# A change to a kernel

A Trainium2 kernel in raw Bass. Each change is traced through the code before it is run; then its result is given, and at the end why.

## The inputs

From the reference program:

~~~python
D_MODEL = 1024
BATCH = 1
SEQ = 1024
DEPTH = 1
DEC_BATCH = 8
DEC_SEQ = 1
PAST_LEN = 1024
PAGE_SIZE = 128
N_META = 16
D_RWKV = D_MODEL // 2
RWKV_HEAD = 64
H_RWKV = D_RWKV // RWKV_HEAD
LORA_DECAY = 64
LORA_A = 64
LORA_GATE = 128
D_FOX = D_MODEL // 2
FOX_HEAD = 64
H_FOX = D_FOX // FOX_HEAD
D_FF = 4 * D_MODEL
Q_BLOCK = 128
D_SHIFT = 3 * D_RWKV + LORA_DECAY + LORA_A + LORA_GATE
D_FOX_IN = 3 * D_FOX + H_FOX
D_GATES = 2 * D_MODEL
D_IN = D_SHIFT + D_FOX_IN + D_GATES
RMS_EPS = 1e-6
GN_EPS = 64e-5
kernel_name = 'rwkv7_fox_gated_hybrid_step'
~~~

The reference program's inputs, by name, type and shape:

~~~text
x_prompt: float32 [1, 1024, 1024]
x_sample: float32 [8, 1, 1024]
state_shift: float32 [1, 8, 1792]
state_wkv: float32 [1, 8, 8, 64, 64]
cache_k: float32 [1, 80, 128, 8, 64]
cache_v: float32 [1, 80, 128, 8, 64]
cache_logf: float32 [1, 80, 128, 8]
page_table: int32 [8, 8]
meta_tokens: float32 [16, 1024]
norm_mix: float32 [1, 1024]
w_in: float32 [1, 1024, 5384]
mu_shift: float32 [1, 1792]
w0: float32 [1, 512]
w_decay_up: float32 [1, 64, 512]
a0: float32 [1, 512]
w_a_up: float32 [1, 64, 512]
w_g_up: float32 [1, 128, 512]
k_k: float32 [1, 512]
k_a: float32 [1, 512]
r_k: float32 [1, 8, 64]
ln_x_w: float32 [1, 512]
ln_x_b: float32 [1, 512]
b_forget: float32 [1, 8]
w_br_rwkv: float32 [1, 512, 1024]
w_br_fox: float32 [1, 512, 1024]
w_out: float32 [1, 1024, 1024]
norm_ffn: float32 [1, 1024]
w_ffn_up: float32 [1, 1024, 4096]
w_ffn_down: float32 [1, 4096, 1024]
norm_final: float32 [1024]
~~~

## The kernel

This version passes the check below. Parts that the changes do not touch are left out, as marked.

~~~python
from contextlib import ExitStack
import numpy as np
import concourse.bass as bass
from concourse import mybir
from concourse.alu_op_type import AluOpType as ALU
F32 = mybir.dt.float32
F32R = mybir.dt.float32r
I32 = mybir.dt.int32
ACT = mybir.ActivationFunctionType
AX = mybir.AxisListType
P = 128
D = 1024
KT = D // P
T_META, SEQ, DEC = 16, 1024, 8
TP = T_META + SEQ
TS = TP + DEC
TT = 1050
NG, G = 3, TT // 3
C = 104
NC = TP // C
HD = 64
NH = 8
# ... lines 23 to 33 left out
N_LV = 7
# ... lines 35 to 38 left out
PV_RW, PV_FOX, PV_GATE, PV_BR, PV_OUT, PV_FF = 7, 6, 8, 8, 4, 32
V_FOX0 = PV_RW
V_GATE0 = V_FOX0 + PV_FOX
V_BR0 = V_GATE0 + PV_GATE
# ... lines 43 to 45 left out
PV_FILL = PV_FOX + PV_GATE
C_FOX = PV_FOX
NS = 6
SB_COLS = 56904
class Order:
    def __init__(self, eng, sem):
        self.eng, self.sem, self.base, self.n = eng, sem, 0, 0
# ... lines 53 to 56 left out
    def enter(self, i, per, first=0):
        self.outer, self.per = self.base + self.n, per
# ... lines 59 to 62 left out
class Steps:
    def __init__(self, sem, names):
        self.sem, self.names, self.next = sem, names, 0
    def after(self, c, name):
        return c * len(self.names) + (self.names.index(name) + 2)
    def before(self, c):
        return c * len(self.names) + 1
# ... lines 70 to 73 left out
def build(nc, A):
    with ExitStack() as ctx:
        def sem(name):
            return ctx.enter_context(nc.semaphore(name))
# ... lines 78 to 80 left out
        PS = ctx.enter_context(nc.psum_tensor("ps", [P, 8, 512], F32))
# ... lines 82 to 84 left out
        cneg_dram = nc.dram_tensor("cneg_dram", [NH, TP], F32, kind="Internal").ap()
# ... lines 86 to 91 left out
        def keep_tensor(name, *dims):
# ... lines 93 to 104 left out
        lfT = keep_tensor("log_forget", TT)
        ht_at = placed
        HT = keep_tensor("normed", KT, TT)
# ... lines 108 to 122 left out
        class Region:
            def __init__(self, at, n):
                self.at, self.end = at, at + n
            def take(self, *dims):
                n = 1
                for d in dims:
                    n *= d
                v = view(self.at, *dims)
                self.at += n
                assert self.at <= self.end, (self.at, self.end)
                return v
# ... lines 134 to 138 left out
        ar_end = SB_COLS - HP * TT - 8 * HP * DEC
# ... lines 140 to 150 left out
        unit_done = sem("unit_done")
        evac = [sem("evac0"), sem("evac1")]
        act_order, dve_order = sem("act_order"), sem("dve_order")
        out_stored, kv_stored, sh_stored = sem("out_stored"), sem("kv_stored"), sem("sh_stored")
        sp_stored = sem("sp_stored")
# ... lines 156 to 192 left out
        def pe_unit_split(pe, v, s, x, ready=None, of=BRO, nk=KT):
# ... lines 194 to 206 left out
            last.then_inc(unit_done, 1)
        def act_split(act, v, s, of=BRO):
            act.wait_ge(w_in[s], 16 * (v + 1))
            if not isinstance(v, int) or v > 0:
                act.wait_ge(unit_done, 2 * v + s - 1)
            act.copy(of[0][s][0], W[:, s]).then_inc(w_hi[s], 1)
        def dve_split(dve, v, s, of=BRO):
# ... lines 214 to 217 left out
        def pe_norm(pe, n, groups=range(NG)):
# ... lines 219 to 240 left out
        def dve_add_square(dve, n, k, slot):
# ... lines 242 to 245 left out
            dve.tensor_tensor(sqsum, sqsum, sq[:, slot], ALU.add).then_inc(sq_added, 1)
# ... lines 247 to 255 left out
        class Filler:
            def __init__(self, pe, v, ns=0, first=None):
                self.pe, self.v, self.ns, self.first = pe, v, ns, first
                late = [*range(NS, KT), *range(NS)] if ns or first else range(KT)
                self.left = [(s, g, i, k) for s in range(2) for g in range(NG) for i, k in enumerate(late)]
            def run(self, n=None):
                for s, g, i, k in self.left[:n]:
                    m = NG * s + g
                    at = slice(g * G, (g + 1) * G)
                    if i == 0:
                        if g == 0 and self.ns:
                            self.pe.wait_ge(wf_done[s], self.v - V_FOX0)
                        elif g == 0:
                            self.pe.wait_ge(w_in[s], 16 * self.v + 16)
                        self.pe.wait_ge(sub_read, 2 * NG * self.v + (m + 1 - 2 * NG * V_FOX0))
                    if m == 0 and self.first is not None and k < NS:
                        self.pe.wait_ge(self.first, k + 1)
                    out, w = PS[:, 6 + m % 2, 0:G], W[:, s, k * P:(k + 1) * P]
                    if k < self.ns:
                        wl_ = WL[:, s, k * P:(k + 1) * P]
                        self.pe.matmul(out, fill_w(s, k), HF[:, k, at], start=False, stop=False)
                        self.pe.matmul(out, fill_w(s, k), HL[:, k, at], start=False, stop=False)
                        last = self.pe.matmul(out, wl_, HF[:, k, at], start=False, stop=(i == KT - 1))
                    else:
                        last = self.pe.matmul(out, w, HT[:, k, at], start=(i == 0), stop=(i == KT - 1))
                    if i == KT - 1:
                        last.then_inc(unit_done if g == NG - 1 else sub_done, 1)
                self.left = self.left[n:] if n is not None else []
        def act_fill(act, v, m, dst):
            s, g = divmod(m, NG)
            if g == NG - 1:
                act.wait_ge(unit_done, 2 * v + (s + 1))
            else:
                act.wait_ge(sub_done, 4 * v + (2 * s + g + 1 - 4 * V_FOX0))
            act.copy(dst, PS[:, 6 + m % 2, 0:G]).then_inc(sub_read, 1)
        f_ready, f_read, lf_ready = sem("f_ready"), sem("f_read"), sem("lf_ready")
        cneg_stored, nc_in = sem("cneg_stored"), [sem("nc_in0"), sem("nc_in1")]
        vt_ready, vt_read = sem("vt_ready"), sem("vt_read")
# ... lines 294 to 298 left out
        HN = NC // 2
# ... lines 300 to 320 left out
        r_att = Region(ar, ar_end - ar)
# ... lines 322 to 325 left out
        lft = r_att.take(DEC, NH)
        hmr = r_att.take(HP, NH)
        da_row = r_att.take(16)
        da_col = r_att.take(16)
        da_po = r_att.take(DEC * NH)
        da_o = r_att.take(HP, DEC)
        r_att.take(16)
        da_p = r_att.take(4, P)
        da_dg = r_att.take(DEC * NH)
        assert r_att.at <= ar + 6 * HP * C
        da_pT = QX.rearrange("p a b c -> p (a b c)")[:, 0:4 * P].rearrange("p (g n) -> p g n", g=4)
        da_m = QX.rearrange("p a b c -> p (a b c)")[:, 4 * P:8 * P]
# ... lines 338 to 345 stand in the diff
            if u == 0:
                n_masks += 1
                masks_upto[0] = n_masks
            n_masks += a + 1 < HN
# ... lines 350 to 353 left out
            if a + 1 == HN and i + 1 < HP:
                masks_upto[u + 1] = max(n_masks, masks_first)
        r_mx = Region(r_att.at, 64)
        mx = r_mx.take(2, 2, 2, 4)
        rowsum = r_mx.take(2, 2, 2)
# ... lines 359 to 367 stand in the diff
        lfp_in = sem("lfp_in")
        da_ready = sem("da_ready")
# ... lines 370 to 372 left out
        slots = HT.rearrange("p a b -> p (a b)")
# ... lines 374 to 430 left out
        hf_at = -(-r_ch.at // 8) * 8
        HF = own("fill_high", hf_at, NS, TT, dtype=F32R)
        HL = own("fill_low", ht_at, KT, TT, dtype=F32R)
        wf_at = hf_at + -(-NS * TT // 8) * 8
        WF = [[(0, NS, own("w_fill0", wf_at, NS * P, dtype=F32R))],
              [(0, 4, own("w_fill1a", wg_at, 4 * P, dtype=F32R)),
               (4, NS, own("w_fill1b", wf_at + NS * P, (NS - 4) * P, dtype=F32R))]]
# ... lines 438 to 444 stand in the diff
            act.wait_ge(w_in[s], 16 * i + 16 * (V_FOX0 + 1))
            for k0, k1, t in WF[s]:
                last = act.copy(t, W[:, s, k0 * P:k1 * P])
            last.then_inc(wf_high[s], 1)
        def fill_split_low(dve, i, s):
            dve.wait_ge(wf_high[s], i)
            for k0, k1, t in WF[s]:
                last = dve.tensor_tensor(WL[:, s, k0 * P:k1 * P], W[:, s, k0 * P:k1 * P], t, ALU.subtract)
            last.then_inc(wf_done[s], 1)
# ... lines 454 to 463 left out
        ch_dve = Steps(sem("ch_dve"), [f"scan_{p}" for p in range(HP)] + ["lm", "r", "k", "b", "a", "nat_b", "nat_v"]
                       + [f"mask_{m}{i}" for i in range(2) for m in "kb"] + ["xt_init"]
                       + [f"x_{lv}_{q}_{t}" for lv in LEVELS
# ... lines 467 to 470 left out
        ch_pool = Steps(sem("ch_pool"), [f"bm_{lv}_{b}" for lv in range(N_LV - 1) for b in ("top", "low")] + ["bonus", "gate"])
        ds_pe, ds_act, ds_dve = sem("ds_pe"), sem("ds_act"), sem("ds_dve")
        ds_store, ds_load = sem("ds_store"), sem("ds_load")
        ds_y, ds_yb, ds_var = sem("ds_y"), sem("ds_yb"), sem("ds_var")
        o_pe, o_done = sem("o_pe"), sem("o_done")
# ... lines 476 to 489 stand in the diff
        r_m = Region(ar + KT * TT, 5 * TT + 2 * TT)
# ... lines 491 to 498 left out
        def _(sp):
            def load_w(v, s, wait=True):
                if wait:
                    sp.wait_ge(unit_done, 2 * v + s - 1)
                sp.dma_start(W[:, s, :], A["wu"][bass.ds(2 * v + s, 1), :, :].rearrange("o p n -> (o p) n")
                             if not isinstance(v, int) else A["wu"][2 * v + s]).then_inc(w_in[s], 16)
# ... lines 505 to 509 left out
            sp.dma_start(par, A["par"]).then_inc(par_in, 16)
            for k in range(KT):
                if k < 2:
                    load_w(0, k, wait=False)
                sp.dma_start(HT[:, k, :], A["xt"][:, k, :]).then_inc(x_in[k], 16)
            sp.dma_start(cst, A["cst"]).then_inc(consts_in, 16)
            sp.dma_start(wf, A["wf"]).then_inc(consts_in, 16)
            sp.dma_start(wl, A["wl"]).then_inc(consts_in, 16)
            sp.dma_start(wg, A["wg"]).then_inc(consts_in, 16)
            sp.dma_start(PT_SB[:, :], A["page_table"]).then_inc(ids_in, 16)
            sp.dma_start(sh_in, A["sh"]).then_inc(lora_in, 16)
            def keep_tile(kind, p, src):
                sp.dma_start(chunk_dram[:, kind, p, :], src[:, p, 0:TP]).then_inc(prep_stored, 16)
# ... lines 523 to 532 left out
            sp.dma_start(A["o_sh"], sh_out).then_inc(sh_stored, 16)
# ... lines 534 to 553 left out
            def load_bg(c):
                sp.wait_ge(ch_pool.sem, ch_pool.before(c))
# ... lines 556 to 569 left out
            def sp_gate(x, s):
                sp.wait_ge(sub_read, 2 * NG * x + (2 * NG * PV_FOX + NG * s + NG + 2))
# ... lines 572 to 577 left out
            for p in range(HP):
                sp.wait_ge(gt_read, NG * (p + 1))
                sp.dma_start(bg_dram[:, HP + p, :], GT[:, p, 0:TP]).then_inc(bg_stored, 16)
            for p in range(HP):
                sp.wait_ge(bon_made, p + 1)
                sp.dma_start(bg_dram[:, p, :], BON[:, p, 0:TP]).then_inc(bg_stored, 16)
# ... lines 584 to 591 left out
            sp_chunk(NC - 1, True, False, None)
            sp.wait_ge(ch_pe.sem, ch_pe.before(NC))
            sp.wait_ge(ch_dve.sem, ch_dve.before(NC))
            sp.dma_start(A["o_sp"], St).then_inc(sp_stored, 16)
            sp.dma_start(dS.rearrange("p b h k -> p (b h k)"), A["st"]).then_inc(ds_load, 16)
# ... lines 597 to 601 left out
            def spread(dst, kind):
                for e in range(2):
# ... lines 604 to 609 stand in the diff
                sp.dma_start(dV[e * HD:(e + 1) * HD],
# ... lines 611 to 623 stand in the diff
                  .then_inc(nc_in[i % 2], 16)
            sp.wait_ge(cneg_stored, 16)
            load_nc(0)
# ... lines 627 to 629 left out
                             dU[e * HD:(e + 1) * HD], allow_slow_non_contiguous=True).then_inc(ds_y, 16)
            sp.wait_ge(ds_y, 32)
# ... lines 632 to 638 stand in the diff
                return [[page_id(r + HP * s, pg) for pg in range(NPG)] for s in range(2)]
            def load_keys(pages, s):
                for pg, page in enumerate(pages[s]):
                    sp.dma_start(Kp[s][:, pg, :, :],
                                 A["kp"][bass.ds(page, 1), :, :, :].rearrange("o p h t -> (o p) h t"))\
                      .then_inc(kp_in[s], 16)
            def load_values(pages, s):
                for pg, page in enumerate(pages[s]):
                    sp.dma_start(Vp[s][:, pg, :],
                                 A["vp"][bass.ds(page, 1), :, :].rearrange("o p n -> (o p) n"))\
                      .then_inc(vp_in[s], 16)
            for r in range(HP):
                pages = pages_of(r)
# ... lines 652 to 657 stand in the diff
            for r in range(HP):
                pages = pages_of(r)
# ... lines 660 to 665 left out
                if r == 0:
                    sp.wait_ge(tt_done, tt_upto[6 * HN - 1])
                    load_nc(3)
# ... lines 669 to 673 left out
            def reload(v, s):
                sp.wait_ge(w_split[s], v + (PV_RW - V_BR0))
                load_w(v, s, wait=False)
            sp.wait_ge(out_stored, 16 * 2)
# ... lines 678 to 680 left out
            def x_tile(n):
                sp.dma_start(XT[:, n, :] if isinstance(n, int) else
                             XT[:, bass.ds(n, 1), :].rearrange("p o n -> p (o n)"),
                             A["xt"][:, n, :] if isinstance(n, int) else
                             A["xt"][:, bass.ds(n, 1), :].rearrange("p o n -> p (o n)")).then_inc(x_back, 16)
# ... lines 686 to 700 left out
            for g in range(NG):
                for j in range(KT // 2):
                    sp.wait_ge(out_made, KT * g + 2 * j + 2)
                    sp.dma_start(A["o_y"][:, 2 * j:2 * j + 2, g * G:(g + 1) * G],
                                 HT[:, 2 * j:2 * j + 2, g * G:(g + 1) * G]).then_inc(out_stored, 16)
            sp.wait_ge(kv_stored, 16)
            sp.wait_ge(sp_stored, 16)
            sp.wait_ge(out_stored, 16 * (2 + NG * KT // 2))
        @block.tensor
        def _(pe):
            def first_tile(k, s):
# ... lines 712 to 718 left out
                if k == KT - 1:
                    last.then_inc(unit_done, 1)
# ... lines 721 to 805 left out
            def pe_chunk(c):
# ... lines 807 to 833 left out
                pe.wait_ge(ch_act.sem, ch_act.before(c))
# ... lines 835 to 869 left out
                for lv in LEVELS[:-1]:
                    for q in range(2):
                        if q == 0:
                            pe.wait_ge(ch_pool.sem, ch_pool.after(c, f"bm_{lv}_low"))
                        if lv == 1:
                            wait(ch_act, f"x_{q}")
                        else:
                            wait(ch_dve, f"x_{lv - 1}_{q}_x")
# ... lines 878 to 881 left out
                    for q in range(2):
                        wait(ch_act, f"t1_{lv}_{q}")
                        if lv > 1:
                            wait(ch_dve, f"x_{lv - 1}_{q}_xt")
# ... lines 886 to 898 left out
                for q in range(2):
                    wait(ch_dve, f"x_{lv - 1}_{q}_x")
# ... lines 901 to 906 left out
                for q in range(2):
                    wait(ch_act, f"t1_{lv}_{q}")
                    wait(ch_dve, f"x_{lv - 1}_{q}_xl")
# ... lines 910 to 946 left out
                fill.run()
                if c == NC - 1:
                    y_back(c)
            for c in range(NC):
                pe_chunk(c)
            pe.wait_ge(ch_act.sem, ch_act.before(NC))
# ... lines 953 to 956 left out
            def pe_v(ts):
                for t in ts:
# ... lines 959 to 972 stand in the diff
                last = pe.transpose(PS[:, 2, p * DEC:(p + 1) * DEC], dYn[0:DEC, p * P:(p + 1) * P],
# ... lines 974 to 980 stand in the diff
            def pe_keys(r):
                if r == 0:
# ... lines 983 to 985 left out
                for hp in range(HP):
                    for half in range(2):
                        for s in range(2):
                            m = 32 * (2 * half + s)
                            last = pe.matmul(PS[m:m + 32, 7, :].rearrange("p (g t) -> p g t", g=4),
                                             QX[:, hp, r + HP * s], Kp[s][:, 4 * half:4 * half + 4, hp, :],
                                             start=(r == 0 and hp == 0), stop=False, skip_group_check=True)
# ... lines 993 to 1097 left out
            def values(u, x):
# ... lines 1099 to 1104 left out
                for qt, s0 in chains(u)[x:x + 1]:
                    at = (1 - x) * C
                    for b in range(qt + 1):
                        for e in range(2):
                            col = i * P + e * HD
                            last = pe.matmul(PS[e * HD:(e + 1) * HD, 6, at:at + C], vnat[0:C, b, col:col + HD],
                                             PTm[0:C, u % 2, e, s0 + b], start=(b == 0), stop=(b == qt),
                                             skip_group_check=True)
                if x == 1:
                    last.then_inc(pv_done, 1)
# ... lines 1115 to 1120 stand in the diff
                    scores(u + 2, 1)
# ... lines 1122 to 1134 left out
            pe_unit_split(pe, V_BR0, 0, YS, lambda k: pe.wait_ge(y_split, k + 1), of=BRO, nk=HP)
            pe.wait_ge(da_step, 11)
            pe_unit_split(pe, V_BR0, 1, FOXS, lambda k: pe.wait_ge(f_split, k + 1), of=BRO, nk=HP)
# ... lines 1138 to 1190 left out
            pe.wait_ge(w_split[1], PAIRS - PV_FILL)
            pe.wait_ge(evac[1], PAIRS - 1 - PV_FILL)
            pe_end(0, 0, KT)
            pe_end(1, 0, KT)
            pe.wait_ge(evac[0], PAIRS - PV_FILL)
# ... lines 1196 to 1201 left out
        def _(act):
# ... lines 1203 to 1233 left out
            act.copy(g3(f_part), grp(0)).then_inc(f_kept, 1)
            act.wait_ge(mixed, RW_T)
            act.activation(RW[:, 13, :], RW[:, 13, :], ACT.Sigmoid).then_inc(pa, 1)
            def gate_kept(n0, n1):
                for n in range(n0, n1):
                    p, g = divmod(n, NG)
                    act.wait_ge(gt_done, n + 1)
                    if p < HP:
                        act.copy(GT[:, p, g * G:(g + 1) * G], PS[:, 6 + n % 2, 0:G]).then_inc(gt_read, 1)
# ... lines 1243 to 1258 left out
            for kind, src in ((1, KK), (2, BB), (3, RW[:, HP:2 * HP]), (5, RW[:, 2 * HP:3 * HP])):
                order(act.copy(d_col[:, kind], src[:, :, TP:TS]))
            order(act.copy(bg_col[:, HP:2 * HP], GT[:, :, TP:TS]))
            order(act.activation(d_col[:, 0], LW[:, :, TP:TS], ACT.Exp, scale=-E_HALF))
            act.sem_inc(d_col_ready, 1)
            act.wait_ge(bon_made, HP)
            order(act.copy(bg_col[:, 0:HP], BON[:, :, TP:TS]))
# ... lines 1266 to 1269 left out
            def gate_out(x, m):
                s, g = divmod(m, NG)
# ... lines 1272 to 1278 stand in the diff
                    else:
                        s, g = divmod(m, NG)
                        act_fill(act, c + V_FOX0, m, FX[:, bass.ds(2 * c + s, 1), g * G:(g + 1) * G]
# ... lines 1282 to 1285 left out
                act.wait_ge(ch_pe.sem, ch_pe.before(c))
                act.wait_ge(ch_dve.sem, ch_dve.before(c))
                act.wait_ge(st_in, 16 * c + 16)
                ch_act.done(act.copy(Vc, CH[:, 2]), "v")
# ... lines 1290 to 1304 left out
                for q in range(2):
                    wait(ch_pe, f"x_{q}")
                    ch_act.done(act.copy(quad(Xm, q), PS[0:C, q, 0:4 * HB]), f"x_{q}")
                out(2)
                for lv in LEVELS:
                    for q in range(2):
                        wait(ch_pe, f"t1_{lv}_{q}")
                        if lv > 1:
                            wait(ch_pe, f"t2_{lv - 1}_{q}")
                        part = slice(0, C) if lv < N_LV - 1 else low
# ... lines 1315 to 1321 stand in the diff
                            act.wait_ge(bg_stored, 16 * 2 * HP)
                        act.copy(HF[:, lv - 1], HT[:, lv - 1, :]).then_inc(hf_made, 1)
# ... lines 1324 to 1339 left out
            act_chunk(0, False, early=False)
            with act.Fori(1, C_FOX) as c:
# ... lines 1342 to 1348 stand in the diff
                     PS[0:HP * DEC, 0:2, :].rearrange("p a b -> p (a b)")[:, 0:6 * P]).then_inc(ds_act, 1)
# ... lines 1350 to 1364 stand in the diff
                                      gate_dram[bass.ds(2 * x + s, 1)].rearrange("o p n -> (o p) n"), SGs[:, s])\
                           .then_inc(g_stored[s], 16)
                        v = 2 * x + (2 * (V_GATE0 + 1) + s)
# ... lines 1368 to 1376 stand in the diff
            order(act.activation(dst4[0:DEC, 2], dst4[0:DEC, 1], ACT.Ln, scale=1.0 / HD,
                                 bias=par[0:DEC, V_GEPS:V_GEPS + 1]))
            act.activation(dst4[0:DEC, 3], dst4[0:DEC, 2], ACT.Exp, scale=-0.5).then_inc(ds_act, 1)
            gate_pair(PV_GATE - 1, range(NG))
            act.wait_ge(ds_pe, 2)
            for p in range(HP):
# ... lines 1383 to 1389 stand in the diff
                    for e in range(2):
                        last = tt_last[u, x, e]
# ... lines 1392 to 1395 left out
            def act_blocks(u):
                for c, (c0, c1) in enumerate(CUTS):
                    for e in range(2) if c == 1 else range(1):
                        act.wait_ge(pt_done, 6 * u + 2 * c + e + 1)
                        if c == 0 and u >= 2:
# ... lines 1401 to 1407 stand in the diff
                act.wait_ge(g_stored[s], 16 * (PV_GATE + 1))
            for u in range(N_UN):
# ... lines 1410 to 1424 left out
            for k in range(HP):
                act.copy(YS[0][:, k], YT[:, k, :]).then_inc(yh_made, 1)
            act_split(act, V_BR0, 1, of=BRO)
            act.wait_ge(da_step, 11)
            for k in range(HP):
                act.copy(FOXS[0][:, k], FX[:, k, :]).then_inc(fh_made, 1)
# ... lines 1431 to 1440 left out
            for k in range(KT):
                j, s = divmod(k, 2)
                act_split(act, j + (V_OUT0 + 1), s, of=BRO)
                act.wait_ge(evac[s], j + (V_OUT0 - PV_FILL + 1))
# ... lines 1445 to 1448 left out
            def act_up(c):
                with act.Fori(0, KT // 2) as j:
                    for s in range(2):
                        act_split(act, KT * c + j + (V_FF0 + 1), s)
                        act.wait_ge(evac[s], KT * c + j + (V_FF0 - PV_FILL + 1))
# ... lines 1454 to 1463 left out
            for j in range(KT // 2):
                for s in range(2):
# ... lines 1466 to 1468 left out
                    act.wait_ge(evac[s], v + 1 - PV_FILL)
# ... lines 1470 to 1495 left out
        def _(dve):
# ... lines 1497 to 1517 left out
            def mix_pair(i, more, tiles=range(2)):
                for s in tiles:
# ... lines 1520 to 1522 left out
                    dve.wait_ge(unit_done, 2 * i + (s + 1))
# ... lines 1524 to 1532 left out
                    dve.scalar_tensor_tensor(cut(0, TT), mtmp, par[:, bass.ds(2 * i + (V_MU + s), 1)],
                                             cut(0, TT), ALU.mult, ALU.add).then_inc(mixed, 1)
# ... lines 1535 to 1580 left out
            order(dve.memset(XTF[low, :, top], 0.0))
            order(dve.tensor_copy(identP[top], ident[top, 0:HB]))
# ... lines 1583 to 1589 stand in the diff
                    ch_dve.done(ins, name)
                    dve.wait_ge(ch_dve.sem, ch_dve.after(c, name))
                dve.wait_ge(ch_pe.sem, ch_pe.before(c))
                dve.wait_ge(st_in, 16 * c + 16)
                for p in range(HP):
                    done(dve.tensor_tensor_scan(Lc[:, p], ones[:, 0:C], CH[:, 3, p], 0.0, ALU.mult, ALU.add),
# ... lines 1596 to 1618 left out
                wait(ch_pool, "bm_0_low")
# ... lines 1620 to 1623 left out
                for lv in LEVELS:
                    def moved(bank, part, n):
                        return PS[part, bank, 0:4 * HB].rearrange("p (a b) -> p a b", a=4)[:, :, 0:n]
                    if lv < N_LV - 1:
                        part = slice(0, C) if lv < N_LV - 2 else top
                        for q in range(2):
                            wait(ch_pe, f"t2x_{lv}_{q}")
                            done(dve.tensor_tensor(quad(Xm, q)[part], quad(Xm, q)[part], PS[part, 2 + q, 0:4 * HB],
                                                   ALU.subtract), f"x_{lv}_{q}_x")
                    for q in range(2):
                        wait(ch_pe, f"t2_{lv}_{q}")
                        four = slice(4 * q, 4 * q + 4)
                        if lv < N_LV - 2:
                            done(dve.tensor_tensor(quad(XTr, q), quad(XTr, q), PS[0:C, 4 + q, 0:4 * HB],
                                                   ALU.subtract), f"x_{lv}_{q}_xt")
                        elif lv < N_LV - 1:
                            done(dve.tensor_tensor(XTF[top, four, top], XTr[top, four], moved(4 + q, top, HB),
                                                   ALU.subtract), f"x_{lv}_{q}_xt")
                            done(dve.tensor_tensor(XTF[low, four, low], XTr[low, four, 0:HR], moved(4 + q, low, HR),
                                                   ALU.subtract), f"x_{lv}_{q}_xl")
# ... lines 1644 to 1651 stand in the diff
                    return ap.unsqueeze(2).to_broadcast([C, NH, HD])
                def by_head(ap):
# ... lines 1654 to 1659 left out
                done(dve.tensor_reduce(gst[0:C, 0].rearrange("p (e a) -> p e a", e=2), y, AX.X, ALU.add), "sum")
# ... lines 1661 to 1667 left out
                done(dve.tensor_reduce(gst[0:C, 1].rearrange("p (e a) -> p e a", e=2), by_head(Zm[0:C]), AX.X,
                                       ALU.add), "var")
                wait(ch_act, "rstd")
                done(dve.tensor_tensor(ych, ych, spread4(3), ALU.mult), "norm")
            dve_chunk(0, early=False)
            dve.wait_ge(hf_made, NS)
            dve.wait_ge(unit_done, 2 * V_FOX0 + 2)
            for k in range(NS):
# ... lines 1676 to 1686 stand in the diff
            order(dve.memset(f_ones[0:NH], 1.0))
            order(dve.tensor_tensor_scan(f_c[0:NH], f_ones[0:NH], lfT[0:NH, 0:TP], 0.0, ALU.mult, ALU.add))
            dve.tensor_scalar(f_c[0:NH], f_c[0:NH], -1.0 / SCALE, None, ALU.mult).then_inc(lf_ready, 1)
# ... lines 1690 to 1694 left out
            for e in range(2):
                half = slice(e * HD, (e + 1) * HD)
                for hp in range(HP):
# ... lines 1698 to 1701 left out
                order(dve.scalar_tensor_tensor(
                    qkd[half].rearrange("p b (a e) -> p a b e", e=2)[:, :, :, e], FX[half, 0:HP, TP:TS], SCALE,
                    FX[half, HP:2 * HP, TP:TS], ALU.mult, ALU.mult))
            order(dve.tensor_tensor(lfd[0:NH], lfT[0:NH, TP:TS].unsqueeze(2).to_broadcast([NH, DEC, NH]),
                                    ident[0:NH, 0:NH].unsqueeze(1).to_broadcast([NH, DEC, NH]), ALU.mult))
            order(dve.tensor_reduce(da_col[:, 0:NH], ident.rearrange("p (a h) -> p h a", h=NH), AX.X, ALU.add))
            order(dve.tensor_reduce(da_po[:, 0:16], ident.rearrange("p (a h) -> p a h", h=NH), AX.X, ALU.add))
            order(dve.tensor_reduce(da_col[:, NH:NH + HP], da_po[:, 0:16].rearrange("p (q r) -> p r q", q=4), AX.X,
                                    ALU.add))
            dve.tensor_tensor(hmr, da_col[:, NH:NH + HP].unsqueeze(2).to_broadcast([P, HP, NH]),
                              da_col[:, 0:NH].unsqueeze(1).to_broadcast([P, HP, NH]), ALU.mult).then_inc(da_step, 1)
            dve.wait_ge(da_step, 1)
# ... lines 1714 to 1719 stand in the diff
            order(dve.tensor_tensor(dS, dS, dW, ALU.mult))
            order(dve.tensor_tensor(dT, dB, on_keys(dU), ALU.mult))
            order(dve.tensor_tensor(dS, dS, dT, ALU.subtract))
            order(dve.tensor_tensor(dT, dK, on_keys(dV), ALU.mult))
            dve.tensor_tensor(dS, dS, dT, ALU.add).then_inc(ds_dve, 1)
            dve.wait_ge(ds_dve, 2)
            dve.wait_ge(ds_load, 16 * 13)
            order(dve.tensor_tensor(dT, dS, dR, ALU.mult))
            dve.tensor_reduce(dU, dT, AX.X, ALU.add).then_inc(ds_dve, 1)
# ... lines 1729 to 1792 left out
            def dve_decode(u):
                if K_END < u < K_END + 5:
                    dve.wait_ge(pv_done, u - 1)
                if u == K_END:
# ... lines 1797 to 1799 left out
                    dve.tensor_tensor(lft, lft, lfd, ALU.add).then_inc(da_step, 1)
# ... lines 1801 to 1833 left out
            for u in range(-2, N_UN):
# ... lines 1835 to 1841 left out
                if u == 0:
                    dve.wait_ge(out_stored, 16 * 2)
                    for s in range(2):
                        dve.wait_ge(g_stored[s], 16 * (PV_GATE + 1))
# ... lines 1846 to 1880 left out
            with dve.Fori(0, KT) as n:
                for s in range(2):
                    dst = MG[:, bass.ds(n, 1), :].rearrange("p o n -> p (o n)") if s == 0 else gtmp
                    dve.wait_ge(sg_ready, 2 * n + (s + 1))
                    dve.wait_ge(unit_done, 2 * n + (2 * V_BR0 + s + 1))
                    dve.tensor_tensor(g3(dst), g3(SG[:, s]), grp(s), ALU.mult).then_inc(evac[s], 1)
                    dve.wait_ge(evac[s], n + (V_BR0 - PV_FILL + 1))
# ... lines 1888 to 1892 left out
                dve.tensor_tensor(dst, dst, gtmp, ALU.add).then_inc(mg_ready, 1)
# ... lines 1894 to 1900 left out
            def residual(j, unit, s):
                dst = g3(XT[:, bass.ds(2 * j + s, 1), :].rearrange("p o n -> p (o n)"))
                dve.wait_ge(unit_done, unit)
                dve.tensor_tensor(dst, dst, grp(s), ALU.add).then_inc(evac[s], 1)
# ... lines 1905 to 1914 left out
            def dve_up(c):
                with dve.Fori(0, KT // 2) as j:
                    for s in range(2):
                        dve.wait_ge(unit_done, 2 * KT * c + 2 * j + (2 * V_FF0 + s + 1))
# ... lines 1919 to 1945 left out
            def end_add(g):
                part = XT[:, KT - 1, g * G:(g + 1) * G]
                dve.wait_ge(end_done, g + 1)
                dve.tensor_tensor(part, part, PS[:, NG + g, 0:G], ALU.add).then_inc(end_added, 1)
# ... lines 1950 to 1965 left out
        def _(pool):
            pool.sem_inc(ch_pool.sem, 1)
            with pool.Fori(0, NC) as c:
                pool.wait_ge(ch_dve.sem, ch_dve.after(c, "mask_b1"))
                for lv in range(N_LV - 1):
# ... lines 1971 to 1974 left out
                    for part, name in ((top, "top"), (low, "low")):
                        n = part.stop - part.start
                        mask = cst[part, C_LV + lv * C + part.start:C_LV + lv * C + part.stop]
                        ch_pool.done(pool.tensor_tensor(Bm[lv % 2][part, :, 0:n], MB[part, :, 0, part],
                                                        mask.unsqueeze(1).to_broadcast([n, NH, n]), ALU.mult),
                                     f"bm_{lv}_{name}")
                        pool.wait_ge(ch_pool.sem, ch_pool.after(c, f"bm_{lv}_{name}"))
                pool.wait_ge(bg_in, 16 * c + 16)
                pool.wait_ge(ch_act.sem, ch_act.after(c, f"y_{HP - 1}"))
                here = YT[:, :, bass.ds(c * C, C)]
                ch_pool.done(pool.tensor_tensor(here, here, BGc[:, 0:HP], ALU.add), "bonus")
# ... lines 1986 to 1991 stand in the diff
            pool.tensor_tensor(YT[:, :, TP:TS], YT[:, :, TP:TS], bg_col[:, HP:2 * HP], ALU.mult).then_inc(o_done, 1)
            mask = cst[0:C, C_AM:C_AM + C].unsqueeze(1)
            def first_masks(i):
                pool.wait_ge(nc_in[i % 2], 16 * (i // 2 + 1))
                last = (NC - 1) * C
                pool.tensor_tensor(nc8[i % 2][0:C, :, last:], nc8[i % 2][0:C, :, last:],
                                   mask.to_broadcast([C, 2, C]), ALU.add)
                pool.tensor_tensor(nc5[i % 2][0:C].rearrange("p e (b t) -> p (e b) t", t=C),
                                   nc8[i % 2][0:C, :, 0:HN * C], mask.to_broadcast([C, 2 * HN, C]), ALU.add)\
                    .then_inc(nc_masked, 1)
            def next_masks(i, a):
                pool.wait_ge(tt_done, tt_upto[3 * (HN * i + a) + 2])
# ... lines 2004 to 2006 left out
                pool.tensor_copy(nc5[i % 2][0:C, :, up:up + C], nc8[i % 2][0:C, :, up:up + C]).then_inc(nc_masked, 1)
# ... lines 2008 to 2032 left out
def lay_out(inp):
# ... lines 2034 to 2046 left out
    gates = np.stack([gr, gf], 1).reshape(2 * KT, P, D)
# ... lines 2048 to 2077 left out
    sp = o["o_sp"].reshape(2, HD, HP, HD).transpose(2, 0, 3, 1).reshape(NH, HD, HD)
# ... lines 2079 to 2098 left out
~~~

## The check

Each version is built for the chip and then run in the instruction-level simulator with its race detector on. The run must end, and the outputs must be finite and agree with the reference within bounds. A version can fail by a data race, a semaphore race, a deadlock, NaN or inf, wrong values, a read of memory that it has not written, or a refusal by the build. The simulator fills memory that was never written with NaN and refuses most reads of bytes that still belong to an earlier tile.

## Change 1, to the kernel above

~~~diff
--- before.py
+++ after.py
@@ -338,8 +338,8 @@
         r_att.at = ar + 6 * HP * C
         PTm = r_att.take(2, 2, SL, C)
         Sm = [r_att.take(2, SL, C) for _ in range(3)]
+        nc5 = [r_att.take(2, HN * C) for _ in range(2)]
         nc8 = [r_att.take(2, TP) for _ in range(2)]
-        nc5 = [r_att.take(2, HN * C) for _ in range(2)]
         masks_upto, n_masks = {}, 0
         for u in range(N_UN):
             i, a = divmod(u, HN)
@@ -359,9 +359,6 @@
         rowinv = r_mx.take(2, 2, 2)
         vnat = view(ar_end - NC * 512, NC, 512)
         assert r_mx.at <= ar_end - NC * 512
-        r_f = Region(ar_end - NC * 512 - 2 * TT, 2 * TT)
-        f_neg, f_t = r_f.take(TT), r_f.take(TT)
-        f_c, f_ones = f_neg[:, 0:TP], f_t[:, 0:TP]
         ids_in = sem("ids_in")
         kp_in = [sem("kp_in0"), sem("kp_in1")]
         vp_in = [sem("vp_in0"), sem("vp_in1")]
@@ -438,7 +435,7 @@
         WL = own("w_fill_low", w_at, 2, D, dtype=F32R)
         assert r_ch.at <= GT_at and wf_at + (2 * NS - 4) * P <= ar_end
         wf_high, wf_done = [sem("wf_high0"), sem("wf_high1")], [sem("wf_done0"), sem("wf_done1")]
-        hf_made, hl_made, h_restored = sem("hf_made"), sem("hl_made"), sem("h_restored")
+        hf_made, hl_made = sem("hf_made"), sem("hl_made")
         def fill_w(s, k):
             return [t[:, (k - k0) * P:(k - k0 + 1) * P] for k0, k1, t in WF[s] if k0 <= k < k1][0]
         def fill_split_high(act, i, s):
@@ -476,14 +473,19 @@
         r_ds = Region(ar, ar_end - ar)
         r_ds.take(6 * HP * C + 2 * TT)
         dS = r_ds.take(DEC // 2, NH, HD)
-        dW, dT = r_ds.take(DEC // 2, NH, HD), r_ds.take(DEC // 2, NH, HD)
-        dKK, dB, dK = (r_ds.take(DEC // 2, NH, HD) for _ in range(3))
+        dW, dKK = r_ds.take(DEC // 2, NH, HD), r_ds.take(DEC // 2, NH, HD)
         dR = dKK
         dV, dU = r_ds.take(DEC // 2, NH), r_ds.take(DEC // 2, NH)
         d_nat = view(r_ds.at, 6, P)
         dYn, dSQ = r_ds.take(512), r_ds.take(512)
         dst4 = r_ds.take(4, NH)
-        assert r_ds.at <= ar_end - NC * 512 - 2 * TT
+        r_f = Region(r_ds.at, 2 * TT)
+        f_neg, f_t = r_f.take(TT), r_f.take(TT)
+        f_c, f_ones = f_neg[:, 0:TP], f_t[:, 0:TP]
+        dT = r_ds.take(DEC // 2, NH, HD)
+        r_ds.at = r_f.at
+        dB, dK = r_ds.take(DEC // 2, NH, HD), r_ds.take(DEC // 2, NH, HD)
+        assert r_ds.at <= hf_at
         sg_ready, sg_used, mg_ready = sem("sg_ready"), sem("sg_used"), sem("mg_ready")
         ff_raw, ff_hi, ff_ready, x_back = sem("ff_raw"), sem("ff_hi"), sem("ff_ready"), sem("x_back")
         MG = FX[:, HP:3 * HP, :]
@@ -604,6 +606,8 @@
                     sp.dma_start(dst[e * HD:(e + 1) * HD].rearrange("p b h k -> p (b h k)"),
                                  samp_dram[kind, e * (DEC // 2):(e + 1) * (DEC // 2), :]
                                  .rearrange("b n -> (b n)").partition_broadcast(HD)).then_inc(ds_load, 16)
+            sp.wait_ge(ch_pool.sem, ch_pool.before(NC))
+            sp.wait_ge(sp_stored, 16)
             for dst, kind in ((dKK, 1), (dW, 0), (dB, 2), (dK, 3)):
                 spread(dst, kind)
             for e in range(2):
@@ -611,13 +615,13 @@
                              samp_dram[5, e * (DEC // 2):(e + 1) * (DEC // 2), :]
                              .rearrange("b (h v) -> v b h", h=NH),
                              allow_slow_non_contiguous=True).then_inc(ds_load, 16)
+            sp.wait_ge(lf_ready, 1)
+            sp.dma_start(cneg_dram, f_c[0:NH, :]).then_inc(cneg_stored, 16)
+            sp.dma_start(A["o_lf"], lfT[0:NH, :]).then_inc(out_stored, 16)
             sp.wait_ge(ds_dve, 1)
             spread(dR, 4)
             sp.wait_ge(ds_dve, 2)
             sp.dma_start(A["o_ss"], dS.rearrange("p b h k -> p (b h k)")).then_inc(out_stored, 16)
-            sp.wait_ge(lf_ready, 1)
-            sp.dma_start(cneg_dram, f_c[0:NH, :]).then_inc(cneg_stored, 16)
-            sp.dma_start(A["o_lf"], lfT[0:NH, :]).then_inc(out_stored, 16)
             def load_nc(i):
                 sp.dma_start(nc8[i % 2][0:C].rearrange("p e t -> p (e t)"),
                              cneg_dram[2 * i:2 * i + 2, :].rearrange("h t -> (h t)").partition_broadcast(C))\
@@ -632,7 +636,6 @@
             sp.dma_start(dYn[0:DEC], ysamp_dram.rearrange("b h v -> b (h v)")).then_inc(ds_yb, 16)
             sp.wait_ge(ds_dve, 4)
             sp.wait_ge(ds_pe, 2)
-            load_nc(1)
             sp.dma_start(A["o_kv"], FX[:, HP:3 * HP, :]).then_inc(kv_stored, 16)
             sp.wait_ge(ids_in, 16)
             def pages_of(r):
@@ -652,6 +655,8 @@
                 sp.wait_ge(kp_used, r + 1)
                 for s in range(2):
                     load_keys(pages, s)
+                if r == 0:
+                    load_nc(1)
                 if r == 1:
                     sp.wait_ge(tt_done, tt_upto[3 * HN - 1])
                     load_nc(2)
@@ -959,14 +964,12 @@
                     if t >= 2:
                         pe.wait_ge(vt_read, t - 1)
                     for hp in range(HP):
-                        last = pe.transpose(PS[0:C, 3 + t % 2, hp * P:(hp + 1) * P],
+                        last = pe.transpose(PS[0:C, 4 + t % 2, hp * P:(hp + 1) * P],
                                             FX[:, 2 * HP + hp, t * C:(t + 1) * C], ident)
                     last.then_inc(vt_ready, 1)
-            Filler(pe, V_GATE0 + (NC - C_FOX), first=h_restored).run()
-            pe_v(range(NC))
-            with pe.Fori(V_GATE0 + (NC - C_FOX) + 1, V_BR0 - 1) as v:
-                Filler(pe, v).run()
-            last_gates = Filler(pe, V_BR0 - 1)
+            for v in range(V_GATE0 + (NC - C_FOX), V_BR0 - 1):
+                Filler(pe, v, NS).run()
+            last_gates = Filler(pe, V_BR0 - 1, NS)
             last_gates.run(NG * KT)
             pe.wait_ge(ds_dve, 4)
             for p in range(HP):
@@ -974,7 +977,6 @@
                                     ident[0:DEC, 0:DEC])
             last.then_inc(ds_pe, 1)
             last_gates.run()
-            pe.wait_ge(vt_read, NC)
             pe.wait_ge(sub_read, 2 + 2 * NG * PV_FILL)
             pe.wait_ge(ds_act, 2 + HP)
             pe.sem_inc(kp_used, 1)
@@ -1115,6 +1117,9 @@
             for u in range(2):
                 for c in range(3):
                     scores(u, c)
+                    n = 3 * u + c
+                    pe_v(range(2 * n, min(2 * n + 2, NC)))
+            pe.wait_ge(vt_read, NC)
             for u in range(N_UN):
                 if u + 2 < N_UN:
                     scores(u + 2, 0)
@@ -1272,7 +1277,7 @@
                 if g == 0:
                     act.wait_ge(g_stored[s], 16 * x + 16)
                 act_fill(act, x + V_GATE0, m, SGs[:, s, g * G:(g + 1) * G])
-            def act_chunk(c, gates, early=True, late=True):
+            def act_chunk(c, gates, early=True):
                 def out(m):
                     if gates:
                         gate_out(c - C_FOX, m)
@@ -1315,7 +1320,7 @@
                         ch_act.done(act.copy(quad(T1, q)[part], PS[part, q, 0:4 * HB]), f"t1_{lv}_{q}")
                     if lv == 4:
                         out(3)
-                    if lv == 5 and late:
+                    if lv == 5:
                         fill_split_high(act, c + 1, 0)
                     if not early:
                         if lv == 1:
@@ -1342,7 +1347,7 @@
                 act_chunk(c, False)
             with act.Fori(C_FOX, NC - 1) as c:
                 act_chunk(c, True)
-            act_chunk(NC - 1, True, late=False)
+            act_chunk(NC - 1, True)
             act.wait_ge(ch_pe.sem, ch_pe.before(NC))
             act.wait_ge(ds_pe, 1)
             act.copy(d_nat[0:HP * DEC].rearrange("p k c -> p (k c)"),
@@ -1350,15 +1355,18 @@
             act.wait_ge(sp_stored, 16)
             act.wait_ge(ch_pool.sem, ch_pool.before(NC))
             act.wait_ge(f_read, 1)
-            act.wait_ge(h_restored, NS)
             order(act.activation(f_t[0:NH], lfT[0:NH], ACT.Abs))
             order(act.activation(f_t[0:NH], f_t[0:NH], ACT.Exp, scale=-1.0))
             act.activation(f_t[0:NH], f_t[0:NH], ACT.Ln,
                            bias=cst[0:NH, C_ONE:C_ONE + 1]).then_inc(f_read, 1)
-            def gate_pair(x, groups=range(2 * NG)):
+            def gate_pair(x, groups=range(2 * NG), more=True):
                 for m in groups:
                     gate_out(x, m)
                     s, g = divmod(m, NG)
+                    if m == 1:
+                        fill_split_high(act, x + PV_FOX, 1)
+                    if m == NG + 1 and more:
+                        fill_split_high(act, x + (PV_FOX + 1), 0)
                     if g == NG - 1:
                         act.wait_ge(sub_read, 2 * NG * x + (2 * NG * PV_FOX + NG * s + NG + 2))
                         act.dma_start(gate_dram[2 * x + s] if isinstance(x, int) else
@@ -1368,9 +1376,6 @@
                         act.dma_start(W[:, s, :], A["wu"][v] if isinstance(x, int) else
                                       A["wu"][bass.ds(v, 1), :, :].rearrange("o p n -> (o p) n")).then_inc(w_in[s], 16)
             gate_pair(NC - C_FOX)
-            for t in range(NC):
-                act.wait_ge(vt_ready, t + 1)
-                act.copy(vnat[0:C, t, :], PS[0:C, 3 + t % 2, :]).then_inc(vt_read, 1)
             with act.Fori(NC - C_FOX + 1, PV_GATE - 1) as x:
                 gate_pair(x)
             act.wait_ge(ds_var, 1)
@@ -1383,7 +1388,11 @@
                 act.activation(YT[:, p, TP:TS], PS[:, 2, p * DEC:(p + 1) * DEC], ACT.Identity,
                                scale=par[:, V_LW + p:V_LW + p + 1],
                                bias=par[:, V_LB + p:V_LB + p + 1]).then_inc(ds_act, 1)
-            gate_pair(PV_GATE - 1, range(NG, 2 * NG))
+            gate_pair(PV_GATE - 1, range(NG, 2 * NG), more=False)
+            def v_out(ts):
+                for t in ts:
+                    act.wait_ge(vt_ready, t + 1)
+                    act.copy(vnat[0:C, t, :], PS[0:C, 4 + t % 2, :]).then_inc(vt_read, 1)
             def exps(u):
                 i = u // HN
                 for x, (qt, s0) in enumerate(chains(u)):
@@ -1401,7 +1410,9 @@
                             act.wait_ge(pv_done, u - 1)
                         act.copy(PTm[0:C, u % 2, e, c0:c1].rearrange("p b t -> p (b t)"),
                                  PS[0:C, 4 + e, 0:(c1 - c0) * C]).then_inc(pt_read[e], 1)
+            v_out(range(6))
             exps(0)
+            v_out(range(6, NC))
             exps(1)
             act.wait_ge(out_stored, 16 * 2)
             for s in range(2):
@@ -1583,7 +1594,7 @@
             order(dve.tensor_copy(identP[low], ident[low, HB:2 * HB]))
             order(dve.memset(YT[:, :, TS:TT], 0.0))
             dve.sem_inc(ch_dve.sem, 1)
-            def dve_chunk(c, early=True, late=True):
+            def dve_chunk(c, early=True):
                 def wait(steps, name):
                     dve.wait_ge(steps.sem, steps.after(c, name))
                 def done(ins, name):
@@ -1644,8 +1655,7 @@
                         else:
                             done(dve.tensor_scalar(XTF[top, four, low], moved(4 + q, top, HR), -1.0, None, ALU.mult),
                                  f"x_{lv}_{q}_xt")
-                if late:
-                    fill_split_low(dve, c + 1, 0)
+                fill_split_low(dve, c + 1, 0)
                 def heads(ap):
                     return ap.rearrange("p (h v) -> p h v", h=NH)
                 def spread(ap):
@@ -1676,11 +1686,7 @@
                 dve.tensor_tensor(HL[:, k], HT[:, k, :], HF[:, k], ALU.subtract).then_inc(hl_made, 1)
             with dve.Fori(1, NC - 1) as c:
                 dve_chunk(c)
-            dve_chunk(NC - 1, late=False)
-            dve.wait_ge(unit_done, 2 * (V_FOX0 + NC - 1) + 2)
-            for k in range(NS):
-                dve.tensor_tensor(HT[:, k, :], HL[:, k].bitcast(F32), HF[:, k].bitcast(F32), ALU.add)\
-                   .then_inc(h_restored, 1)
+            dve_chunk(NC - 1)
             dve.wait_ge(f_read, 2)
             order(dve.tensor_scalar(lfT[0:NH], lfT[0:NH], 0.0, None, ALU.min))
             order(dve.tensor_tensor(lfT[0:NH], lfT[0:NH], f_t[0:NH], ALU.subtract))
@@ -1714,6 +1720,7 @@
             def on_keys(ap):
                 return ap.unsqueeze(3).to_broadcast([P, DEC // 2, NH, HD])
             dve.wait_ge(ds_load, 16 * 11)
+            dve.wait_ge(cneg_stored, 16)
             order(dve.tensor_tensor(dT, dS, dKK, ALU.mult))
             order(dve.tensor_reduce(dU, dT, AX.X, ALU.add))
             dve.sem_inc(ds_dve, 1)
@@ -1986,6 +1993,10 @@
                 pool.wait_ge(ch_pool.sem, ch_pool.after(c, "bonus"))
                 pool.sem_inc(bonus_added, 1)
                 ch_pool.done(pool.tensor_tensor(here, here, BGc[:, HP:2 * HP], ALU.mult), "gate")
+            fill_split_low(pool, NC, 1)
+            for i in range(NC + 1, PV_FILL):
+                for s in range(2):
+                    fill_split_low(pool, i, s)
             pool.wait_ge(ds_act, 2 + HP)
             pool.tensor_tensor(YT[:, :, TP:TS], YT[:, :, TP:TS], bg_col[:, 0:HP], ALU.add).then_inc(o_done, 1)
             pool.wait_ge(o_done, 1)
~~~

### Trace

1. Hunks in diff order.
- `nc5` and `nc8` swap places. `f_neg`/`f_t` leave the top of the arena. `h_restored` is removed.
- `r_ds` is packed anew: `dS, dW, dKK, dV, dU, d_nat/dYn, dSQ, dst4`, then `f` overlaid by `dT`, then `dB, dK`, bounded by `hf_at`.
- SP gains waits on `ch_pool` and `sp_stored`. The `cneg` store moves ahead of `ds_dve` 1. `load_nc(1)` moves behind `kp_used`.
- PE keeps split fillers (`NS`) for pairs 17 to 20. `pe_v` moves into the first six scores, banks 4 and 5.
- ACT splits high weights in chunk 9 and in `gate_pair`. `v_out` replaces the early V copies.
- DVE drops the restore of HT, splits low in chunk 9, and waits `cneg_stored`. Pool takes the remaining low splits.

2. Split counts. Filler v waits `wf_done[s] >= v - V_FOX0`, with V_FOX0 = 7. Pairs 17, 18, 19, 20 need 10, 11, 12, 13.
- ACT chunk 9 issues (10,0). `gate_pair(4)` issues (10,1) at m=1 and (11,0) at m=4. The Fori x=5,6 issues (11,1),(12,0),(12,1),(13,0). `gate_pair(7, range(NG))` issues (13,1); its second half starts at m=3 with `more=False`, so nothing is extra.
- Lows: DVE does (10,0) and Pool does (10,1), then 11 to 13 with s 0, 1. NC + 1 = 11 and PV_FILL = 14. Both orders match ACT's and every count is met.

3. Can ACT hang in chunk 9 at `w_in[0] >= 16*10 + 16*8 = 288`, pair 17? `sp_gate(3,0)` asks `sub_read` 18+36+3+2 = 59, the third group of s=0. `out(2)` comes before the level loop, so the read precedes `lv == 5`. The placement of the load in `sp_chunk` is left out. The old filler for pair 17 needed the same load, but not this early, so a small doubt remains.

4. Later trips. In `gate_pair(x)`, m=4 waits for pair x+14, half 0, which ACT itself issued at m=2. At m=1 half 1 comes from m=5 of the previous x. PE needs `wf_done[1]` only from m=3. For x=7, Pool finishes (13,1) after ACT's m=1, and only then waits `ds_act` 6; ACT supplies that later without needing Pool's `o_done`. No cycle is found.

5. Does splitting overwrite live weights? `w_in[s]` for the next pair is raised by a DMA issued after `sub_read` of the last group of that half. That follows PE's matmuls, which followed `wf_done`. So W, WF and WL are all free. The same chain orders DVE's last `wf_done[0]` increment before Pool's first; half 1 is ordered likewise through the SP load. A wait met by the wrong engine's increment does not arise.

6. Pool operands: W, WF and WL are all in SBUF, and the subtract is fp32. PSUM is not touched, which the Trainium skill's GPSIMD page forbids. Each low split reads and writes the same partitions, so the cross-core hazard between consecutive Pool instructions does not apply.

7. Filler arithmetic. With `ns`, k order is 6, 7, 0..5. The first matmul, k=6 from HT, has `start=True`; the split terms have `start=False`, and stop falls on the last. DVE wrote HL only for k below NS, so HT columns 6 and 7 remain. `last_gates.run(NG * KT)` takes 24 entries, half 0 exactly.

8. Offsets from `ar`. HP*C = 416; `r_ds` starts at 2496 + 2100 = 4596. dS 4596, dW 6644, dKK 8692, dV/dU 10740, dYn 10804, dSQ 11316, dst4 11828, f 11860 to 13960, dT 11860 to 13908, dB 13960, dK 16008 to 18056. The assertion needs `hf_at - ar >= 18056`; r_ch is left out, so its total cannot be formed.

9. `d_nat` now lies at 10804 to 11572, written by ACT after `ch_pe.before(NC)` and `ds_pe` but before its Pool and `sp_stored` waits. Could BGc or St lie there? The old `dKK` covered 10740 to 12788 and SP wrote it without the `ch_pool.before(NC)` and `sp_stored` waits, in a version whose race check passed. So neither Pool's nor St's pending reads are in that range. DVE's norm precedes PE's last work. This closes on the old layout's addresses.

10. `dKK` now covers old `dT`, and `dB/dK` reach 18056. The new `ch_pool.before(NC)` and `sp_stored` waits precede those spreads. `f_t` is written by ACT after the same two waits, and DVE writes `f_ones` and `f_c` only after `f_read` 2, which ACT raises behind them.

11. dT over f_c: DVE waits `cneg_stored` 16 before its first dT write. SP issues that store after `lf_ready`, which DVE raises earlier. `ds_load` stays 1 + 8 + 2 = 11 transfers. `out_stored` is only read at 32 here, so swapping its two stores is harmless.

12. Attention region. Taking SL = 11 from the chain lengths, PTm is 2496 to 7072, Sm 7072 to 13936, nc5 13936 to 16016, nc8[0] 16016 to 18096, nc8[1] 18096 to 20176. `load_nc(0)` overwrites dK after `ds_dve` 2, when the last dK product is consumed. Its end is 40 columns past the asserted bound 18056; if `hf_at - ar` were between 18056 and 18096 it would race with HF. That value is unseen and the window is narrow. nc5 lies below HF, so early masks are safe. nc8[1] may overlap HF, and its load follows `kp_used` 1, incremented after all `sub_read`.

13. dYn now lies under Sm[1]. DVE writes Sm only from scores, and PE issues those after the transposes reading dYn; the Trainium skill says matmuls complete in program order. dU is stored before `ds_y` 32, dS before `out_stored` 32.

14. vnat overlaps HF and WF. ACT writes it after `vt_ready`, whose transposes follow every filler. `pe_v` covers t = 0..9 in pairs, and n = 5 gives an empty range. t reuses a bank after `vt_read >= t-1`, meaning t-2 was copied. Blocks in banks 4/5 begin after `vt_read` 10. FX V columns are first overwritten by MG, far later.

15. Order on ACT: `v_out(0..5)` needs scores(0,*), which need only DVE reads and masks. exps(0) then has its inputs; tiles 6 to 9 need scores(1,0) and (1,1), for which exps(1) is not required. First masks of pair 1, if early, get their load after `kp_used` 1, before scores. No circle shows. QX's location, possibly in the formerly free HF area, is left out.

16. Weighing: no printed line yields a fault. The riskiest new access is dT over f_c, closed by `dve.wait_ge(cneg_stored, 16)`; next is `load_nc(0)` beside HF, resting on an unseen `hf_at`. The forecast is a pass, with a race as the main alternative.

Verdict before the run: it passes the check (chance of passing: 76 in 100).

### Result

The version passed the check. It also gave the right result on a Trainium2 chip.

## Why change 1 passed

A near version failed with a data race:

~~~text
RaceCondition: Single-core race (core 0)
WRITE(arena_58) without proper synchronization with prior op READ(arena_58) that updates sp_stored to 16, but this WRITE only waited on sp_stored >= 0. Both are SDMA packets (numbered per (queue, engine) ring, over the whole run, in the order their producers registered them): prior is packets on HWDGE queue of SP (qSPDynamicHW) engines 0,1,2,3,4,5,6,7,8,9,10,11,12,13,14,15 (#176 on engine 0); current is packets on HWDGE queue of SP (qSPDynamicHW) engines 0,1,2,3,4,5,6,7,8,9,10,11,12,13,14,15 (#189 on engine 0): the two DMAs spray these bytes over their engines differently (or the simulator doe [cut]
[cut]
~~~

From that version to this one:

~~~diff
--- before.py
+++ after.py
@@ -608,4 +608,5 @@
                                  .rearrange("b n -> (b n)").partition_broadcast(HD)).then_inc(ds_load, 16)
             sp.wait_ge(ch_pool.sem, ch_pool.before(NC))
+            sp.wait_ge(sp_stored, 16)
             for dst, kind in ((dKK, 1), (dW, 0), (dB, 2), (dK, 3)):
                 spread(dst, kind)
~~~

The re-packed `r_ds` moves destinations of SP's loads. Old `dKK` started 10740 columns from `ar`; new `dKK` takes 8692 to 10740, which was `dT`, written by DVE. New `dK` ends at 18056, where the old one ended at 16884. SP issues `sp.dma_start(A["o_sp"], St)` and soon afterwards the spreads. The waits on `ch_pe` and `ch_dve` before that store show that St is final, not that the store has finished reading it. `ch_pool.before(NC)` concerns Pool's work only.

`sp.wait_ge(sp_stored, 16)` closes this. The near version differs by that line alone. Its message names a prior READ that raises `sp_stored` to 16 and a later WRITE that had waited only for 0, both on SP's queue. The reader is therefore the St store; the writer is likely the `dKK` spread or the tail of `dK`, since the message names no destination and St's address is left out.

The deciding rule is in the Trainium skill's DMA page: nothing orders DMAs across the 16 engines, and the issuing engine must wait for the full completion count. The message agrees. Before the change, the old addresses of the spreads protected St without that wait; DVE's writes to old `dT` came only after ACT's own `sp_stored` wait, through `f_read`. A chip run of the near version is not run.

The trace in hindsight. The forecast was right. Step 10 decided it, by placing both new waits before the spreads, but it never said that `sp_stored` guards the pending read of St. Step 16 ranked dT over f_c as the riskiest access, while the near run shows the St store against a spread. Step 9 inferred St's place from the old layout; steps 3, 8, 12 and 15 touched left-out lines, and step 12 took SL = 11 as a guess. The pass settles, for the simulator, the doubts about the load placement in step 3, the 40 columns beside HF in step 12 and QX in step 15; none is a fault of the passing version.

To carry over. When a re-packed arena gives a DMA destination new bytes, look for earlier stores still reading them and require a wait that shows the store complete, such as one on its own completion semaphore, before the load is issued, even when both DMAs go out on one queue, if the two spray these bytes over their engines differently.
